# Gated attention, recurrence and spatial-mixing block with a normalised output projection

A Trainium2 kernel in raw Bass, and a series of changes to it. Each change is traced through the code, then its result is given.

The kernel projects 1032 tokens (1024 prompt, 8 sample) through 19 weight tiles in three column groups of 344. Each fp32 product of a projection is built from three float32r products of high and low parts. The tensor engine accumulates in the eight banks of `ps`; the vector engine evacuates the tiles, mostly scaled by `rstdB`, the inverse root mean square of each token. A separate memory projection gives `kv`, scaled by `rstd`, for the attention, while other tiles feed a convolution with a gated scan and a spatial mixing. The mixed result is projected by `w_out`, normalised per token, scaled by `g_post` and added to the input. Each engine runs its own program, and counting semaphores such as `z_done`, `z_used`, `root_done` and `rstdB_done` order every shared buffer and PSUM bank.

## The inputs

The reference program's inputs, by name, type and shape:

~~~text
x_prompt: float32 [1, 1024, 1024]
x_sample: float32 [8, 1, 1024]
mem_prompt: float32 [1, 256, 1024]
cache_mem_k: float32 [1, 8, 256, 4, 64]
cache_mem_v: float32 [1, 8, 256, 4, 64]
state_conv: float32 [1, 8, 3, 384]
state_h: float32 [1, 8, 384]
g_pre: float32 [1, 1024]
g_post: float32 [1, 1024]
w_in: float32 [1, 1024, 2432]
w_out: float32 [1, 1024, 1024]
g_v: float32 [1, 384]
w_s: float32 [1, 4, 128, 128]
b_s: float32 [1, 4, 128]
w_conv: float32 [1, 4, 384]
b_conv: float32 [1, 384]
w_a: float32 [1, 8, 48, 48]
b_a: float32 [1, 384]
w_x: float32 [1, 8, 48, 48]
b_x: float32 [1, 384]
lru_lambda: float32 [1, 384]
g_mem: float32 [1, 1024]
w_mk: float32 [1, 1024, 256]
w_mv: float32 [1, 1024, 256]
~~~

## The kernel

This version passes the check below. Parts that the changes do not touch are left out, as marked.

~~~python
from contextlib import ExitStack
import numpy as np
import concourse.bass as bass
from concourse import mybir
F = mybir.dt.float32
R = mybir.dt.float32r
ALU = mybir.AluOpType
ACT = mybir.ActivationFunctionType
AX = mybir.AxisListType
P = 128
DM = 1024
NT, NS = 1024, 8
TT = NT + NS
KT = DM // P
NG = 3
GN = TT // NG
NCH = NT // P
LASTC = TT - P
WF = 2 * P
NL = 32
EPS = 1e-6
NM, MT = 256, 2
NH, HD = 4, 64
AH, AD = 4, 96
AW = AH * AD
LRU_C = 8.0
T_Q, T_GC, T_XB, T_V, T_GA, T_GB, T_U, N_TILES = 0, 2, 4, 7, 10, 13, 16, 19
ATT0 = 4
PAR = {}
# ... lines 30 to 34 left out
N_PAR = _at
K_ORDER = [3, 4, 5, 6, 7, 0, 1, 2]
MIX_BANKS = (6, 7, 4)
GATE_PAIRS = [(0, 0), (1, 0), (0, 1), (1, 1), (2, 1), (1, 2), (2, 2)]
class Tally:
    def __init__(self, eng, sem):
        self.eng, self.sem, self.base, self.k = eng, sem, 0, 0
    def mark(self, ins):
        ins.then_inc(self.sem, 1)
        self.k += 1
    def wait(self):
        self.eng.wait_ge(self.sem, self.base + self.k)
    def link(self, ins):
        self.mark(ins)
        self.wait()
def build(nc, d):
    with ExitStack() as ctx:
        def sb(name, shape, dt=F):
            return ctx.enter_context(nc.sbuf_tensor(name, shape, dt))
        def sem(name):
            return ctx.enter_context(nc.semaphore(name))
# ... lines 56 to 79 left out
        ps = ctx.enter_context(nc.psum_tensor("ps", [P, 8, 512], F))
        with nc.sbuf_tensor("mixT", [P, KT, TT], F) as mixT, \
             nc.sbuf_tensor("zT", [P, 11, TT], F) as zT, \
             nc.sbuf_tensor("x_ring", [P, 2, TT], F) as x_ring, \
             nc.sbuf_tensor("probsT", [P, TT], F) as probsT:
# ... lines 85 to 89 left out
        def over(name, at, shape):
            nonlocal filled
            if at > filled:
                sb(f"gap_{name}", [P, at - filled])
            filled = at + int(np.prod(shape[1:]))
            return sb(name, shape, R)
# ... lines 96 to 125 left out
        def wo_source(n):
            if n in (0, 1, 7):
                return w_stage[:, n % 7, :]
            return wo_early[:, n - 2, :] if n < 6 else zT[:, 0, 0:DM]
        def pc(name, i=0, n=1):
            return par[:, PAR[name] + i:PAR[name] + i + n]
# ... lines 132 to 184 left out
        def _(sp):
            def load_w(m, slot):
                sp.dma_start(w_stage[:, slot, :], d["w_tiles"][m]).then_inc(w_in[slot], 16)
            def load_cache(n):
                if n >= 6:
                    sp.wait_ge(cache_read, n - 5)
                src = d["kcT"][n] if n < NS else d["vc"][n - NS]
                sp.dma_start(cache_ring[:, n % 6, :], src).then_inc(c_in[n % 6], 16)
# ... lines 193 to 242 left out
            def load_wo(n):
                sp.dma_start(wo_source(n), d["w_out"][K_ORDER[n]]).then_inc(wo_in[n], 16)
# ... lines 245 to 256 left out
            def load_x(c0, slot):
                sp.dma_start(x_ring[:, slot, 0:DM], d["x_all"][bass.ds(c0, P), :]).then_inc(x_in[slot], 16)
# ... lines 259 to 262 left out
            sp.wait_ge(cache_read, 2 * NS)
            sp.dma_start(g_post, d["g_post"].partition_broadcast(P)).then_inc(gpost_in, 16)
            sp.wait_ge(wo_done, 1)
            load_wo(7)
            with sp.Fori(0, 3) as i:
                for v in range(2):
                    u = 1 - v
                    sp.wait_ge(y_ready, i * 2 + (v + 1))
                    sp.dma_start(d["o_y"][bass.ds(i * (2 * P) + v * P, P), :], y_out[:, u, :]).then_inc(y_stored[u], 16)
                    load_x(i * (2 * P) + (2 + v) * P, u)
            sp.wait_ge(ys_ready, 1)
            sp.dma_start(d["o_y"][NT:TT, :], y_s[NL - NS:NL].rearrange("p a b -> p (a b)")).then_inc(ys_stored, 16)
            sp.wait_ge(y_ready, 7)
            sp.dma_start(d["o_y"][6 * P:7 * P, :], y_out[:, 1, :]).then_inc(y_stored[1], 16)
            for n in range(2):
                half = slice(n * 512, (n + 1) * 512)
                sp.wait_ge(y_last, n + 1)
                sp.dma_start(d["o_y"][7 * P:NT, half], y_out[:, 0, half]).then_inc(y_stored[0], 16)
            sp.wait_ge(y_stored[0], 16 * 5)
            sp.wait_ge(y_stored[1], 16 * 4)
# ... lines 283 to 288 left out
        def _(pe):
            def parts(g, slot, k, cols, x, bank):
                wk = slice(k * P, (k + 1) * P)
                for n, (w, xx) in enumerate(((w_hi, x_hi), (w_hi, x_lo), (w_lo, x_hi))):
                    last = pe.matmul(ps[:, bank, 0:GN], w[:, slot, wk], xx[:, k, cols],
                                     start=(x == 0 and n == 0), stop=(x == KT - 1 and n == 2))
                return last
            def gemm(m, g, slot, between=None):
                if g == 0:
                    pe.wait_ge(wlo_done, m + 1)
                pe.wait_ge(z_used, g + 1 if isinstance(m, int) and m == 2 else m * 3 + (g - 2))
                last_use = isinstance(m, int) and m == N_TILES - 1 and g == NG - 1
                for x, k in enumerate(K_ORDER if last_use else range(KT)):
                    last = parts(g, slot, k, slice(g * GN, (g + 1) * GN), x, g)
                    if between and x < KT - 1:
                        between(x)
                    if last_use and x < KT - 1:
                        last.then_inc(x_free, 1)
                last.then_inc(z_done, 1)
            def start_tiles(m, k):
                if m == 0 and k == 0:
                    pe.wait_ge(wfirstlo_done, 1)
                elif (m, k) in ((0, WF // P), (1, 0)):
                    pe.wait_ge(wlo_done, m + 1)
                if m == 0:
                    pe.wait_ge(xlo_done, k + 1)
                for g in range(NG):
                    last = parts(g, m, k, slice(g * GN, (g + 1) * GN), k, 3 * m + g)
                    if k == KT - 1:
                        last.then_inc(z_done, 1)
            for k in range(KT):
                start_tiles(0, k)
                if k in (2, 4, 6):
                    start_tiles(1, k // 2 - 1)
            for k in range(3, KT):
                start_tiles(1, k)
            gemm(2, 0, 0)
            pe.wait_ge(xsum_done, KT - 1)
            pe.wait_ge(const_set, 4)
            pe.wait_ge(z_used, 6)
            for g in range(NG):
                pe.matmul(ps[:, 5 + g, 0:GN], ones[:, :], probs[:, g * GN:(g + 1) * GN],
                          start=True, stop=True).then_inc(rstdp_done, 1)
            gemm(2, 1, 0)
            gemm(2, 2, 0)
            for k in range(KT):
                pe.wait_ge(mlo_done, k // 2 + 1)
                pe.wait_ge(wmlo_done, k // 2 + 1)
                for mt in range(MT):
                    for n, (a, w) in enumerate(((memT_hi, w_mem_hi), (memT_lo, w_mem_hi),
                                                (memT_hi, w_mem_lo))):
                        last = pe.matmul(ps[:, 3 + mt, :], a[:, k, mt * P:(mt + 1) * P], w[:, k, :],
                                         start=(k == 0 and n == 0), stop=(k == KT - 1 and n == 2))
            last.then_inc(kvp_done, 1)
            gemm(3, 0, 1)
            pe.wait_ge(kv_done, 2)
            pe.wait_ge(root_done, 4)
            for t in range(2):
                for mt in range(MT):
                    last = pe.transpose(ps[:, 5, t * NM + mt * P:t * NM + (mt + 1) * P],
                                        kv[:, mt, t * P:(t + 1) * P], ident[:, :])
            last.then_inc(kTp_done, 1)
            gemm(3, 1, 1)
            gemm(3, 2, 1)
            pe.wait_ge(khi_done, 4)
            pe.wait_ge(klo_done, 4)
            pe.wait_ge(vlo_done, 1)
            with pe.Fori(0, 4) as i:
                for u in range(2):
                    m, s = i * 2 + (ATT0 + u), i * 2 + u
                    pe.wait_ge(qc_done, s * 2 + 2)
                    for t in range(2):
                        for hh in range(2):
                            out = ps[:, 3 + hh, t * NM:(t + 1) * NM]
                            pe.matmul(out, q_st[:, u, hh, t, :], k_hh[:, hh, t, :], start=True, stop=False)
                            last = pe.matmul(out, q_st[:, u, hh, t, :], k_ll[:, hh, t, :], start=False, stop=True)
                            if t == 1:
                                last.then_inc(sc_done, 1)
                    gemm(m, 0, u)
                    for b in range(2):
                        pe.wait_ge(p_done, s * 4 + (2 + 2 * b))
                        for n in range(4):
                            last = pe.transpose(ps[:, 5 + b, n * P:(n + 1) * P],
                                                probs[:, (4 * b + n) * P:(4 * b + n + 1) * P], ident[:, :])
# ... lines 373 to 409 left out
            def col0(c):
                return min(c * P, LASTC)
# ... lines 412 to 415 left out
            def v_transpose(c):
                if c == 1:
                    pe.wait_ge(c_done, 8)
                if c >= 2:
                    pe.wait_ge(vt_used, c - 1)
                for j in range(3):
                    last = pe.transpose(ps[:, 6 + c % 2, j * P:(j + 1) * P],
                                        zT[:, 5 + j, col0(c):col0(c) + P], ident[:, :])
                last.then_inc(vt_done, 1)
            for g in range(NG):
                gemm(12, g, 0)
                v_transpose(3 * g)
# ... lines 428 to 430 left out
            def sample_scores(n):
                pe.wait_ge(c_in[n % 6], 16 * (n // 6 + 1))
                for mt in range(MT):
                    for t in range(2):
                        last = pe.matmul(ps[:, 5, mt * 32 + n * NH:mt * 32 + (n + 1) * NH],
                                         cache_ring[:, n % 6, t * NM + mt * P:t * NM + (mt + 1) * P],
                                         qb[:, t, n, :], start=(t == 0), stop=(t == 1))
                last.then_inc(cache_read, 1)
# ... lines 439 to 448 left out
            pe.wait_ge(qb_done, 4)
            for g in range(NG):
                def between(x):
                    if x in (2, 5):
                        sample_scores(3 * g - 1 + x // 3)
# ... lines 454 to 458 left out
            def spatial(c):
                pe.wait_ge(vn_done, c // 4 + 1)
                pe.wait_ge(vt_used if c < 2 else mix_done, 9 if c < 2 else c - 1)
                for h in range(AH):
                    last = pe.matmul(ps[:, 6 + c % 2, h * AD:(h + 1) * AD], wsT[:, h, :],
                                     v_tok[:, c, h * AD:(h + 1) * AD], start=True, stop=True)
                last.then_inc(sp_done, 1)
            pe.wait_ge(w_masked, 1)
            for g in range(NG):
# ... lines 468 to 477 left out
                if g < 2:
                    spatial(3 * g + 2)
            for g in range(NG):
                gemm(15, g, 1)
                if g == 1:
# ... lines 483 to 498 left out
            pe.wait_ge(s3c_done, 1)
            for g in range(NG):
                gemm(16, g, 0)
                pe.wait_ge(a_done, 9)
# ... lines 503 to 508 left out
            def project(c, u, first=False):
                pe.wait_ge(o_done, c + 1)
                for x, k in enumerate(K_ORDER):
                    if first:
                        pe.wait_ge(wo_done, x + 1)
                    for n in range(2):
                        last = product(u, k, n, x)
                last.then_inc(y_done, 1)
            def product(u, k, n, x):
                ok, cols = slice(k * P, (k + 1) * P), slice(n * 512, (n + 1) * 512)
                for part, (o, w) in enumerate(((o_hi, wo_hi), (o_hi, wo_lo), (o_lo, wo_hi))):
                    last = pe.matmul(ps[:, 3 * u + n, :], o[:, u, ok], w[:, k, cols],
                                     start=(x == 0 and part == 0), stop=(x == KT - 1 and part == 2))
                return last
# ... lines 523 to 539 left out
            for n in range(2):
                for x, k in enumerate(K_ORDER):
                    last = product(0, k, n, x)
                last.then_inc(y_half, 1)
        @block.scalar
        def _(act):
            own = Tally(act, act_own)
            def split_w(m, slot, arrived):
                act.wait_ge(w_in[slot], arrived)
                if not isinstance(m, int) or m >= 2:
                    act.wait_ge(z_done, m * 3 + (-3))
                act.activation(w_hi[:, slot, :], w_stage[:, slot, :], ACT.Copy).then_inc(whi_done, 1)
            def split_tile(m):
                split_w(m, m % 2, 16 * (m // 2 + 1))
            act.wait_ge(lam_done, 1)
            act.activation(lt[:, 1, :], lt[:, 0, :], ACT.Exp, scale=-1.0).then_inc(elam_done, 1)
            act.wait_ge(wfirst_in, 16)
            act.activation(w_hi[:, 0, 0:WF], w_stage[:, 0, 0:WF], ACT.Copy).then_inc(wfirsthi_done, 1)
            act.wait_ge(par_in, 16)
            for k in range(KT):
                if k == 1:
                    act.wait_ge(w_in[0], 16)
                    act.activation(w_hi[:, 0, WF:DM], w_stage[:, 0, WF:DM], ACT.Copy).then_inc(whi_done, 1)
                if k == 2:
                    split_tile(1)
                act.wait_ge(xT_in[k], 16)
                act.activation(x_hi[:, k, :], mixT[:, k, :], ACT.Copy, scale=pc("g_pre", k)).then_inc(xhi_done, 1)
            for k in range(KT):
                act.wait_ge(xlo_done, k + 1)
                act.activation(mixT[:, k, :], mixT[:, k, :], ACT.Square).then_inc(xsq_done, 1)
                if k == 3:
                    split_tile(2)
            act.wait_ge(memn_in, 16)
            for mt in range(MT):
                own.link(act.activation(probsT[:, 0:DM], mem_nat[:, mt, :], ACT.Square, accum_out=ssq[:, mt:mt + 1]))
            act.wait_ge(xsum_done, KT - 1)
            for i in range(4):
                kk = slice(2 * i, 2 * i + 2)
                act.wait_ge(memg_done, i + 1)
                act.activation(memT_hi[:, kk, :], memT[:, kk, :], ACT.Copy).then_inc(mhi_done, 1)
                act.wait_ge(wm_in[i], 16)
                act.activation(w_mem_hi[:, kk, :], w_mem[:, kk, :], ACT.Copy).then_inc(mhi_done, 1)
            split_tile(3)
            act.wait_ge(const_set, 5)
            own.wait()
            act.activation(rstd[:, :], ssq[:, :], ACT.Sqrt, scale=1.0 / DM, bias=eps[:, :]).then_inc(root_done, 1)
            for g in range(NG):
                act.wait_ge(rstdp_done, g + 1)
                act.activation(rstdB[:, g * GN:(g + 1) * GN], ps[:, 5 + g, 0:GN], ACT.Sqrt, scale=1.0 / DM,
                               bias=eps[:, :]).then_inc(root_done, 1)
            split_tile(4)
            act.wait_ge(kvp_done, 1)
            act.wait_ge(rstdB_done, 1)
            for mt in range(MT):
                act.activation(kv[:, mt, :], ps[:, 3 + mt, :], ACT.Copy, scale=rstd[:, mt:mt + 1]).then_inc(kv_done, 1)
            act.wait_ge(kv_done, 2)
            act.activation(v_hl[:, :, :, 0:HD], kv[:, :, 256:512].rearrange("p m (h n) -> p m h n", h=NH),
                           ACT.Copy).then_inc(vhi_done, 1)
            def split_q(c0, slot):
                for hh in range(2):
                    r = slice(hh * HD, (hh + 1) * HD)
                    act.activation(q_st[r, slot, hh, :, :], zT[r, 0:2, bass.ds(c0, P)], ACT.Copy).then_inc(qhi_done, 1)
            act.wait_ge(q_done, 2)
            split_q(0, 0)
            act.wait_ge(z_used, 3 * (T_GC + 1))
            act.activation(sig_c[0], mixT[:, 6, :], ACT.Sigmoid).then_inc(gcsig_done, 1)
            act.wait_ge(kTp_done, 1)
            for src in range(2):
                for hh in range(2):
                    r, to = slice(hh * HD, (hh + 1) * HD), (hh + src) % 2
                    act.activation(k_hh[to * HD:(to + 1) * HD, hh, :, :],
                                   ps[r, 5, :].rearrange("p (t n) -> p t n", t=2), ACT.Copy).then_inc(khi_done, 1)
            act.wait_ge(z_used, 3 * (T_GC + 2))
            act.activation(sig_c[1], mixT[:, 7, :], ACT.Sigmoid).then_inc(gcsig_done, 1)
            def attention(s):
                act.wait_ge(negm_done, s + 1)
                for h in range(NH):
                    t, hh = h // 2, h % 2
                    n = hh * 2 + t
                    act.activation(probs[:, h * NM:(h + 1) * NM], ps[:, 3 + hh, t * NM:(t + 1) * NM],
                                   ACT.Exp, bias=negm[:, n:n + 1], scale=HD ** -0.5,
                                   accum_out=sums[:, h:h + 1]).then_inc(p_done, 1)
                for b in range(2):
# ... lines 623 to 635 left out
            def gate_sigmoids(j, g):
                for gate, (dst, bias) in enumerate(((s_r, "b_a"), (s_i, "b_x"))):
                    n = (j * 3 + g) * 2 + gate
                    act.wait_ge(gate_done, n + 1)
                    act.activation(dst[:, g * GN:(g + 1) * GN], ps[:, 3 + n % 3, 0:GN], ACT.Sigmoid,
                                   bias=pc(bias, j)).then_inc(gate_used, 1)
            def decay(j):
                act.wait_ge(gate_used, 6 * (j + 1))
                act.wait_ge(placed, 2 * j)
                act.activation(s_th, s_r, ACT.Tanh, scale=nsp[:, j:j + 1]).then_inc(decay_done, 1)
                act.activation(s_a2, s_r, ACT.Exp, scale=lt[:, 5, j:j + 1]).then_inc(decay_done, 1)
                act.wait_ge(decay_done, 3 * j + 2)
                act.activation(s_r, s_r, ACT.Exp, scale=nsp[:, j:j + 1]).then_inc(decay_done, 1)
            def place(j):
                act.wait_ge(scan_done, 2 * (j + 1))
                act.wait_ge(gate_done, 6 * min(j + 2, 3))
                act.wait_ge(ixc_done, j + 1)
                act.activation(mixT[:, 3 + j, :], s_th, ACT.Copy).then_inc(placed, 1)
                act.activation(h_last[:, j, :], s_th[:, NT - 1:TT], ACT.Copy).then_inc(placed, 1)
            def root_b(j):
                act.wait_ge(rest_done, j + 1)
                act.activation(s_th, s_th, ACT.Sqrt, scale=-1.0).then_inc(root_b_done, 1)
            split_tile(13)
            act.wait_ge(pv_done, NCH)
# ... lines 660 to 665 left out
            act.wait_ge(conv_stored, 48)
            for g in range(NG):
                for c in range(3 * g, 3 * g + 3):
                    if c % 3 == 2:
# ... lines 670 to 679 left out
            act.wait_ge(vsum_done, 9)
            act.activation(rstdv[:, :], ssv[:, :], ACT.Sqrt, scale=1.0 / AD, bias=eps[:, :]).then_inc(vroot_done, 1)
            act.wait_ge(ga_done, 3)
            act.wait_ge(nsp_done, 1)
# ... lines 684 to 691 left out
            act.wait_ge(kv_stored, 16)
            act.activation(p_s, ps[0:32, 5, 0:NM], ACT.Exp, bias=sst[:, 1:2], scale=HD ** -0.5,
                           accum_out=sst[:, 2:3]).then_inc(sp_exp, 1)
            gate_sigmoids(1, 1)
# ... lines 696 to 702 left out
            split_tile(17)
            for g in range(NG):
                act.wait_ge(z_used, 3 * (T_GB + g + 1))
                act.wait_ge(gbm_done, g)
# ... lines 707 to 714 left out
            def split_o(c0, slot):
                act.activation(o_hi[:, slot, :].rearrange("p (k n) -> p k n", k=KT),
                               mixT[:, :, bass.ds(c0, P)], ACT.Copy).then_inc(ohi_done, 1)
            def y_stats(c, u):
                act.wait_ge(y_done, c + 1)
                if not isinstance(c, int) or c > 0:
                    act.wait_ge(ysq_done, c)
                act.activation(probs[:, 0:DM].rearrange("p (a b) -> p a b", a=2), ps[:, 3 * u:3 * u + 2, :],
                               ACT.Square, accum_out=sy[:, u:u + 1]).then_inc(ysq_done, 1)
                act.wait_ge(ysq_done, c + 1)
                act.activation(ry[:, u:u + 1], sy[:, u:u + 1], ACT.Sqrt, scale=1.0 / DM,
                               bias=eps[:, :]).then_inc(yroot_done, 1)
            act.wait_ge(z_done, 3 * (N_TILES - 1))
            act.wait_ge(c_done, NCH)
# ... lines 729 to 752 left out
            act.activation(sy[0:NL, 3:4], sy[0:NL, 2:3], ACT.Sqrt, scale=1.0 / DM,
                           bias=eps[0:NL, :]).then_inc(ysroot_done, 1)
            with act.Fori(0, 3) as i:
                for v in range(2):
# ... lines 757 to 760 left out
            for n in range(2):
                act.wait_ge(y_half, n + 1)
                act.activation(probs[:, n * 512:(n + 1) * 512], ps[:, n, :], ACT.Square,
                               accum_out=sl[:, n:n + 1]).then_inc(ysq_half, 1)
            act.wait_ge(ysq_half, 2)
            act.wait_ge(yms_done, 1)
            act.activation(ry[:, 0:1], sl[:, 1:2], ACT.Sqrt, scale=1.0 / DM, bias=sl[:, 0:1]).then_inc(yroot_done, 1)
        @block.gpsimd
        def _(pool):
            def low_w(m, slot):
                pool.wait_ge(whi_done, m + 1)
                pool.tensor_tensor(w_lo[:, slot, :], w_stage[:, slot, :], w_hi[:, slot, :].bitcast(F),
                                   ALU.subtract).then_inc(wlo_done, 1)
# ... lines 774 to 778 left out
            pool.memset(ones[:, :], 1.0).then_inc(const_set, 1)
            pool.memset(eps[:, :], EPS).then_inc(const_set, 1)
            pool.wait_ge(wlo_done, 2)
            low_w(2, 0)
# ... lines 783 to 804 left out
            def keep_xc(j):
                pool.wait_ge(gate_used, 6 * (j + 1))
                pool.tensor_tensor(s_i, s_i, mixT[:, 3 + j, :], ALU.mult).then_inc(ixc_done, 1)
# ... lines 808 to 816 left out
            for j in range(3):
                pool.wait_ge(ga_done, j + 1)
                pool.tensor_tensor(mixT[:, j, :], mixT[:, j, :], rstdB[:, :], ALU.mult).then_inc(gar_done, 1)
            low_w(16, 0)
            keep_xc(1)
# ... lines 822 to 824 left out
            def low_o(c0, slot):
                pool.tensor_tensor(o_lo[:, slot, :].rearrange("p (k n) -> p k n", k=KT),
                                   mixT[:, :, bass.ds(c0, P)],
                                   o_hi[:, slot, :].bitcast(F).rearrange("p (k n) -> p k n", k=KT),
                                   ALU.subtract).then_inc(o_done, 1)
            def add_x(c, u, arrived):
                pool.wait_ge(y_used, c + 2)
                pool.wait_ge(x_in[u], arrived)
                pool.tensor_tensor(y_out[:, u, :], y_out[:, u, :], x_ring[:, u, 0:DM], ALU.add).then_inc(y_ready, 1)
            pool.wait_ge(ohi_done, 1)
            low_o(0, 1)
# ... lines 836 to 847 left out
        def _(dve):
            own = Tally(dve, dve_own)
            def evac(m, g, dst):
                dve.wait_ge(z_done, m * 3 + (g + 1))
                dve.tensor_tensor(dst, ps[:, g, 0:GN], rstdB[:, g * GN:(g + 1) * GN], ALU.mult).then_inc(z_used, 1)
            def raw(m, g, dst):
                dve.wait_ge(z_done, m * 3 + (g + 1))
                dve.tensor_copy(dst, ps[:, 3 * m + g, 0:GN]).then_inc(z_used, 1)
            def grp(g):
                return slice(g * GN, (g + 1) * GN)
            dve.wait_ge(par_in, 16)
            own.link(dve.tensor_scalar(lt[:, 2, :], pc("lam", 0, 3), -1.0, None, ALU.mult))
            dve.tensor_tensor(lt[:, 0, :], pc("lam", 0, 3), lt[:, 2, :], ALU.max).then_inc(lam_done, 1)
            def low_w(m, cols):
                return dve.tensor_tensor(w_lo[:, m, cols], w_stage[:, m, cols], w_hi[:, m, cols].bitcast(F),
                                         ALU.subtract)
            dve.wait_ge(wfirsthi_done, 1)
            low_w(0, slice(0, WF)).then_inc(wfirstlo_done, 1)
            for k in range(KT):
                if k in (1, 2):
                    dve.wait_ge(whi_done, k)
                    low_w(k - 1, slice(WF, DM) if k == 1 else slice(0, DM)).then_inc(wlo_done, 1)
                dve.wait_ge(xhi_done, k + 1)
                dve.scalar_tensor_tensor(x_lo[:, k, :], mixT[:, k, :], pc("g_pre", k), x_hi[:, k, :].bitcast(F),
                                         ALU.mult, ALU.subtract).then_inc(xlo_done, 1)
            for k in range(1, KT):
                dve.wait_ge(xsq_done, k + 1)
                dve.tensor_tensor(probs[:, :], mixT[:, 0, :] if k == 1 else probs[:, :], mixT[:, k, :],
                                  ALU.add).then_inc(xsum_done, 1)
                if k == 3:
                    for g in range(NG):
                        raw(0, g, zT[:, 0, grp(g)])
                dve.wait_ge(xsum_done, k)
            for g in range(NG):
                raw(1, g, zT[:, 1, grp(g)])
            for i in range(4):
                kk = slice(2 * i, 2 * i + 2)
                dve.wait_ge(memT_in[i], 16)
                dve.tensor_tensor(memT[:, kk, :], memT[:, kk, :],
                                  pc("g_mem", 2 * i, 2).unsqueeze(2).broadcast_to([P, 2, NM]), ALU.mult).then_inc(memg_done, 1)
                dve.wait_ge(mhi_done, 2 * i + 1)
                dve.tensor_tensor(memT_lo[:, kk, :], memT[:, kk, :], memT_hi[:, kk, :].bitcast(F),
                                  ALU.subtract).then_inc(mlo_done, 1)
            dve.wait_ge(root_done, 1)
            dve.reciprocal(rstd[:, :], rstd[:, :]).then_inc(rstdB_done, 1)
            for g in range(NG):
                dve.wait_ge(root_done, g + 2)
                dve.reciprocal(rstdB[:, grp(g)], rstdB[:, grp(g)]).then_inc(rstdB_done, 1)
                dve.wait_ge(rstdB_done, g + 2)
                evac(2, g, mixT[:, 6, grp(g)])
            for tile in (zT[:, 0, :], zT[:, 1, :]):
                dve.tensor_tensor(tile, tile, rstdB[:, :], ALU.mult).then_inc(q_done, 1)
            dve.wait_ge(elam_done, 1)
            own.link(dve.tensor_scalar(lt[:, 3, :], lt[:, 1, :], 2.0, None, ALU.add))
            own.link(dve.reciprocal(lt[:, 4, :], lt[:, 3, :]))
            own.link(dve.tensor_tensor(lt[:, 3, :], lt[:, 4, :], lt[:, 1, :], ALU.mult))
            own.link(dve.tensor_tensor(lt[:, 4, :], lt[:, 3, :], lt[:, 3, :], ALU.mult))
            own.link(dve.tensor_scalar(lt[:, 5, :], lt[:, 4, :], 1.0 / 17, None, ALU.mult))
            for n in range(15, 2, -2):
                own.link(dve.scalar_tensor_tensor(lt[:, 5, :], lt[:, 5, :], 1.0 / n, lt[:, 4, :], ALU.add, ALU.mult))
            own.link(dve.scalar_tensor_tensor(lt[:, 5, :], lt[:, 5, :], 1.0, lt[:, 3, :], ALU.add, ALU.mult))
            own.link(dve.tensor_scalar(lt[:, 2, :], lt[:, 2, :], 0.0, -LRU_C, ALU.max, ALU.mult))
            own.link(dve.scalar_tensor_tensor(nsp[:, :], lt[:, 5, :], -2.0 * LRU_C, lt[:, 2, :], ALU.mult, ALU.add))
            dve.tensor_scalar(lt[:, 5, :], nsp[:, :], 2.0, None, ALU.mult).then_inc(nsp_done, 1)
            dve.wait_ge(vhi_done, 1)
            dve.tensor_tensor(v_hl[:, :, :, HD:2 * HD], kv[:, :, 256:512].rearrange("p m (h n) -> p m h n", h=NH),
                              v_hl[:, :, :, 0:HD].bitcast(F), ALU.subtract).then_inc(vlo_done, 1)
            dve.wait_ge(khi_done, 4)
            for hh in range(2):
                r = slice(hh * HD, (hh + 1) * HD)
                for to in range(2):
                    dve.tensor_tensor(k_ll[to * HD:(to + 1) * HD, hh, :, :], ps[r, 5, :].rearrange("p (t n) -> p t n", t=2),
                                      k_hh[r, hh, :, :].bitcast(F), ALU.subtract).then_inc(klo_done, 1)
            def gate_c(j):
                dve.wait_ge(gcsig_done, j + 1)
                dve.tensor_tensor(mixT[:, 6 + j, :], mixT[:, 6 + j, :], sig_c[j], ALU.mult)
            gate_c(0)
            for g in range(NG):
                evac(3, g, mixT[:, 7, grp(g)])
            dve.wait_ge(const_set, 3)
            dve.wait_ge(q_done, 2)
# ... lines 929 to 932 left out
            def attend(m, s, c0, dst, between=(None,) * 3):
                for hh in range(2):
                    dve.wait_ge(sc_done, s * 2 + (hh + 1))
                    own.mark(dve.tensor_reduce(mx[:, 2 * hh:2 * hh + 2],
                                               ps[:, 3 + hh, :].rearrange("p (t n) -> p t n", t=2), AX.X, ALU.max))
                own.wait()
                dve.tensor_scalar(negm[:, :], mx[:, :], -HD ** -0.5, None, ALU.mult).then_inc(negm_done, 1)
                if between[0]:
                    between[0]()
                evac(m, 0, dst(0))
                for b in range(2):
                    half = slice(b * 512, (b + 1) * 512)
# ... lines 945 to 947 left out
                dve.wait_ge(p_done, s * 4 + 4)
                own.link(dve.reciprocal(rsum[:, :], sums[:, :]))
                if between[1]:
                    between[1]()
                evac(m, 1, dst(1))
                dve.wait_ge(pv_done, s + 1)
                by_head = attn[:, :].rearrange("p (h n) -> p h n", h=NH)
# ... lines 955 to 958 left out
                if between[2]:
                    between[2]()
                evac(m, 2, dst(2))
                dve.wait_ge(attnT_done, s + 1)
                cols = mixT[:, 6:8, bass.ds(c0, P)]
                dve.tensor_tensor(cols, ps[:, 7, 0:256].rearrange("p (t n) -> p t n", t=2), cols,
                                  ALU.mult).then_inc(c_done, 1)
            def convolve(j):
                xb, xc = zT[:, 2 + j, :], mixT[:, 3 + j, :]
                def tap(back):
                    w = pc("w_conv", 4 * j + 3 - back)
                    own.mark(dve.scalar_tensor_tensor(xc[:, back:NT], xb[:, 0:NT - back], w, xc[:, back:NT],
                                                      ALU.mult, ALU.add))
                    return dve.scalar_tensor_tensor(xc[:, NT:TT], pc("st_conv", 24 * j + 8 * (3 - back), 8), w,
                                                    xc[:, NT:TT], ALU.mult, ALU.add)
                def first():
                    dve.wait_ge(z_used, 3 * (T_XB + j + 1))
                    own.link(dve.tensor_scalar(xc, xb, pc("w_conv", 4 * j + 3), pc("b_conv", j), ALU.mult, ALU.add))
                    own.mark(tap(1))
                def second():
                    own.wait()
                    own.mark(tap(2))
                def third():
                    own.wait()
                    tap(3).then_inc(conv_done, 1)
                return first, second, third
            attend(ATT0, 0, 0, lambda g: zT[:, 2, grp(g)], (lambda: gate_c(1), None, None))
            base, per = own.k, 5
            with dve.Fori(0, 2) as i:
# ... lines 988 to 992 left out
            for m in (7, 8, 9):
                attend(m, m - ATT0, (m - ATT0) * P, lambda g: zT[:, m - 2, grp(g)], convolve(m - 7))
            for m in (10, 11):
                attend(m, m - ATT0, (m - ATT0) * P, lambda g: mixT[:, m - 10, grp(g)])
            def gate_a(j):
                dve.wait_ge(gasig_done, j + 1)
                dve.tensor_tensor(mixT[:, j, :], mixT[:, j, :], (zT[:, 9, :], zT[:, 10, :], s_th)[j],
                                  ALU.mult).then_inc(ga_done, 1)
            def v_sums(c):
                dve.wait_ge(vsq_done, c + 1)
                dve.tensor_reduce(ssv[:, 4 * c:4 * c + 4], v_sq[:, c % 4, :].rearrange("p (h n) -> p h n", h=AH),
                                  AX.X, ALU.add).then_inc(vsum_done, 1)
            def rest(j):
                dve.wait_ge(decay_done, 3 * (j + 1))
                dve.scalar_tensor_tensor(s_th, s_a2, 1.0, s_th, ALU.add, ALU.mult).then_inc(rest_done, 1)
            def scan(j):
                dve.wait_ge(root_b_done, j + 1)
                dve.wait_ge(ixc_done, j + 1)
                own.link(dve.tensor_tensor(s_i, s_i, s_th, ALU.mult))
                dve.tensor_tensor_scan(s_th[:, 0:NT], s_r[:, 0:NT], s_i[:, 0:NT], 0.0, ALU.mult, ALU.add).then_inc(scan_done, 1)
                own.link(dve.tensor_tensor(s_th[:, NT:TT], s_r[:, NT:TT], pc("st_h", 8 * j, 8), ALU.mult))
                dve.tensor_tensor(s_th[:, NT:TT], s_th[:, NT:TT], s_i[:, NT:TT], ALU.add).then_inc(scan_done, 1)
# ... lines 1015 to 1023 left out
            for q, (c0, n) in enumerate(((0, 4), (4, 4), (8, 1))):
                vv = v_tok[:, c0:c0 + n, :].rearrange("p c (h n) -> p (c h) n", h=AH)
                dve.tensor_tensor(vv, vv, rstdv[:, 16 * q:16 * q + 4 * n].unsqueeze(2).broadcast_to([P, 4 * n, AD]),
                                  ALU.mult).then_inc(vr_done, 1)
            evac(13, 0, zT[:, 8, grp(0)])
            rest(0)
            evac(13, 1, zT[:, 8, grp(1)])
            scan(0)
            evac(13, 2, zT[:, 8, grp(2)])
            for g in range(NG):
                evac(14, g, zT[:, 9, grp(g)])
                if g == 0:
                    dve.wait_ge(s2_done, 1)
                    own.link(dve.tensor_reduce(sst[:, 0:1], ps[0:32, 5, 0:NM], AX.X, ALU.max))
                    dve.tensor_scalar(sst[:, 1:2], sst[:, 0:1], -HD ** -0.5, None, ALU.mult).then_inc(snegm_done, 1)
                if g == 2:
                    dve.wait_ge(sp_exp, 1)
                    own.link(dve.reciprocal(sst[:, 3:4], sst[:, 2:3]))
                    dve.tensor_scalar(p_s, p_s, sst[:, 3:4], None, ALU.mult).then_inc(sp_norm, 1)
                for c in range(3 * g, 3 * g + 3):
# ... lines 1044 to 1054 left out
            dve.wait_ge(gar_done, 3)
            for g in range(NG):
                evac(15, g, zT[:, 10, grp(g)])
                for c in range(3 * g, 3 * g + 3):
                    dve.wait_ge(mT_done, c + 1)
# ... lines 1060 to 1065 left out
            def times_u(m, g):
                out = mixT[:, m - T_U, grp(g)]
                dve.wait_ge(z_done, 3 * m + g + 1)
                dve.tensor_tensor(out, ps[:, g, 0:GN], out, ALU.mult).then_inc(z_used, 1)
            dve.wait_ge(a_done, 9)
            def close_b(j):
                dve.wait_ge(placed, 2 * (j + 1))
                dve.wait_ge(gbm_done, j + 1)
                dve.tensor_tensor(mixT[:, 3 + j, :], mixT[:, 3 + j, :], zT[:, 8 + j, :], ALU.mult).then_inc(b_done, 1)
            for g in range(NG):
                times_u(16, g)
                dve.wait_ge(gbsig_done, g + 1)
# ... lines 1078 to 1086 left out
            def low_wo(n):
                k = K_ORDER[n]
                dve.wait_ge(wohi_done, n + 1)
                dve.tensor_tensor(wo_lo[:, k, 0:DM], wo_source(n), wo_hi[:, k, 0:DM].bitcast(F),
                                  ALU.subtract).then_inc(wo_done, 1)
# ... lines 1092 to 1106 left out
            def finish(c, u, stored):
                dve.wait_ge(yroot_done, c + 1)
                own.link(dve.reciprocal(ry[:, u:u + 1], ry[:, u:u + 1]))
                if stored is not None:
                    dve.wait_ge(y_stored[u], stored)
                dve.scalar_tensor_tensor(y_out[:, u, :].rearrange("p (a b) -> p a b", a=2), ps[:, 3 * u:3 * u + 2, :],
                                         ry[:, u:u + 1], g_post.rearrange("p (a b) -> p a b", a=2),
                                         ALU.mult, ALU.mult).then_inc(y_used, 1)
            finish(0, 1, None)
            dve.wait_ge(yslo_done, 1)
            dve.tensor_tensor(y_s, ps[0:NL, 6:8, :], probsT[0:NL, 0:DM].rearrange("p (a b) -> p a b", a=2),
                              ALU.add).then_inc(ysum_done, 1)
            dve.wait_ge(ysroot_done, 1)
            own.link(dve.reciprocal(sy[0:NL, 3:4], sy[0:NL, 3:4]))
            own.link(dve.scalar_tensor_tensor(y_s, y_s, sy[0:NL, 3:4], g_post[0:NL].rearrange("p (a b) -> p a b", a=2),
                                              ALU.mult, ALU.mult))
            dve.wait_ge(xs_in, 16)
            dve.tensor_tensor(y_s, y_s, x_s.rearrange("p (a b) -> p a b", a=2), ALU.add).then_inc(ys_ready, 1)
            finish(1, 0, None)
            finish(2, 1, 16)
            base = own.base + own.k
            with dve.Fori(0, 2) as i:
                for v in range(2):
                    own.base, own.k = i * 2 + (base + v), 0
                    finish(i * 2 + (3 + v), v, i * 16 + (16 + 16 * v))
            own.base, own.k = base + 4, 0
            dve.wait_ge(y_stored[0], 16 * 3)
            dve.wait_ge(x_in[0], 16 * 4)
            halves = [slice(n * 512, (n + 1) * 512) for n in range(2)]
            for n in range(2):
                dve.wait_ge(ysq_half, n + 1)
                if n == 0:
                    dve.tensor_scalar(sl[:, 0:1], sl[:, 0:1], 1.0 / DM, EPS, ALU.mult, ALU.add).then_inc(yms_done, 1)
                dve.tensor_tensor(y_out[:, 0, halves[n]], ps[:, n, :], g_post[:, halves[n]], ALU.mult).then_inc(yg_half, 1)
            dve.wait_ge(yroot_done, 8)
            own.link(dve.reciprocal(ry[:, 0:1], ry[:, 0:1]))
            dve.wait_ge(yg_half, 2)
            for n in range(2):
                dve.scalar_tensor_tensor(y_out[:, 0, halves[n]], y_out[:, 0, halves[n]], ry[:, 0:1],
                                         x_ring[:, 0, halves[n]], ALU.mult, ALU.add).then_inc(y_last, 1)
_OUTS = {"o_y": [TT, DM], "o_kv": [P, MT, 512], "o_conv": [P, 3, 3 + NS], "o_st": [P, 72],
         "o_h": [P, 3, 1 + NS], "o_vs": [NS, AW]}
def kernel(**inputs):
    import concourse.bacc as bacc
    from concourse.bass_utils import run_bass_kernel_spmd
    a = {k: np.asarray(v) for k, v in inputs.items()}
    def tiles(w):
        return w.reshape(-1, P, w.shape[-1]).transpose(1, 0, 2)
    def per_part(v):
        return v.reshape(-1, P).T
    x_all = np.concatenate([a["x_prompt"][0], a["x_sample"][:, 0]], axis=0)
    w_in = a["w_in"][0]
    cuts = {"u": 0, "v": AW, "ga": 2 * AW, "xb": 3 * AW, "gb": 4 * AW, "q": 5 * AW, "gc": 5 * AW + 256}
    order = [("q", 2), ("gc", 2), ("xb", 3), ("v", 3), ("ga", 3), ("gb", 3), ("u", 3)]
    cols = np.concatenate([w_in[:, cuts[n]:cuts[n] + P * t] for n, t in order], axis=1)
    w_tiles = cols.reshape(KT, P, N_TILES, P).transpose(2, 1, 0, 3).reshape(N_TILES, P, DM)
    st = a["state_conv"][0].transpose(2, 1, 0).reshape(3, P, 3, NS).transpose(1, 0, 2, 3).reshape(P, 72)
    sh = a["state_h"][0].T.reshape(3, P, NS).transpose(1, 0, 2).reshape(P, 24)
    wc = a["w_conv"][0].T.reshape(3, P, 4).transpose(1, 0, 2).reshape(P, 12)
    par = np.concatenate([per_part(a["g_pre"][0]), per_part(a["g_mem"][0]), wc, per_part(a["b_conv"][0]),
                          per_part(a["b_a"][0]), per_part(a["b_x"][0]), per_part(a["lru_lambda"][0]),
# ... lines 1168 to 1175 left out
    arrays = {
# ... lines 1177 to 1188 left out
        "w_out": a["w_out"][0].reshape(KT, P, DM),
        "g_post": a["g_post"][0],
    }
    nc = bacc.Bacc("TRN2", target_bir_lowering=False, num_devices=1)
    d, feed = {}, {}
    for name, v in arrays.items():
        v = np.ascontiguousarray(v)
        feed["in_" + name] = v
        d[name] = nc.dram_tensor("in_" + name, list(v.shape), F, kind="ExternalInput").ap()
    for name, shape in _OUTS.items():
        d[name] = nc.dram_tensor(name, shape, F, kind="ExternalOutput").ap()
# ... lines 1200 to 1211 left out
~~~

## The check

Each version is built for the chip and then run in the instruction-level simulator with its race detector on. The run must end, and the outputs must be finite and agree with the reference within bounds. A version can fail by a data race (a PSUM bank conflict among them), a semaphore race, a deadlock, NaN or inf, wrong values, a read of memory that it has not written, or a refusal by the build. The simulator fills memory that was never written with NaN and refuses most reads of bytes that still belong to an earlier tile.

## Change 1, to the kernel above

~~~diff
--- before.py
+++ after.py
@@ -342,7 +342,7 @@
             last.then_inc(kvp_done, 1)
             gemm(3, 0, 1)
             pe.wait_ge(kv_done, 2)
-            pe.wait_ge(root_done, 4)
+            pe.wait_ge(root_done, 3)
             for t in range(2):
                 for mt in range(MT):
                     last = pe.transpose(ps[:, 5, t * NM + mt * P:t * NM + (mt + 1) * P],
@@ -581,15 +581,15 @@
                 act.activation(w_mem_hi[:, kk, :], w_mem[:, kk, :], ACT.Copy).then_inc(mhi_done, 1)
             split_tile(3)
             act.wait_ge(const_set, 5)
-            own.wait()
-            act.activation(rstd[:, :], ssq[:, :], ACT.Sqrt, scale=1.0 / DM, bias=eps[:, :]).then_inc(root_done, 1)
             for g in range(NG):
                 act.wait_ge(rstdp_done, g + 1)
                 act.activation(rstdB[:, g * GN:(g + 1) * GN], ps[:, 5 + g, 0:GN], ACT.Sqrt, scale=1.0 / DM,
                                bias=eps[:, :]).then_inc(root_done, 1)
+            own.wait()
+            act.activation(rstd[:, :], ssq[:, :], ACT.Sqrt, scale=1.0 / DM, bias=eps[:, :]).then_inc(root_done, 1)
             split_tile(4)
             act.wait_ge(kvp_done, 1)
-            act.wait_ge(rstdB_done, 1)
+            act.wait_ge(rstdB_done, 4)
             for mt in range(MT):
                 act.activation(kv[:, mt, :], ps[:, 3 + mt, :], ACT.Copy, scale=rstd[:, mt:mt + 1]).then_inc(kv_done, 1)
             act.wait_ge(kv_done, 2)
@@ -888,13 +888,13 @@
                 dve.wait_ge(mhi_done, 2 * i + 1)
                 dve.tensor_tensor(memT_lo[:, kk, :], memT[:, kk, :], memT_hi[:, kk, :].bitcast(F),
                                   ALU.subtract).then_inc(mlo_done, 1)
-            dve.wait_ge(root_done, 1)
+            for g in range(NG):
+                dve.wait_ge(root_done, g + 1)
+                dve.reciprocal(rstdB[:, grp(g)], rstdB[:, grp(g)]).then_inc(rstdB_done, 1)
+                dve.wait_ge(rstdB_done, g + 1)
+                evac(2, g, mixT[:, 6, grp(g)])
+            dve.wait_ge(root_done, 4)
             dve.reciprocal(rstd[:, :], rstd[:, :]).then_inc(rstdB_done, 1)
-            for g in range(NG):
-                dve.wait_ge(root_done, g + 2)
-                dve.reciprocal(rstdB[:, grp(g)], rstdB[:, grp(g)]).then_inc(rstdB_done, 1)
-                dve.wait_ge(rstdB_done, g + 2)
-                evac(2, g, mixT[:, 6, grp(g)])
             for tile in (zT[:, 0, :], zT[:, 1, :]):
                 dve.tensor_tensor(tile, tile, rstdB[:, :], ALU.mult).then_inc(q_done, 1)
             dve.wait_ge(elam_done, 1)
@@ -1134,10 +1134,11 @@
             dve.wait_ge(x_in[0], 16 * 4)
             halves = [slice(n * 512, (n + 1) * 512) for n in range(2)]
             for n in range(2):
-                dve.wait_ge(ysq_half, n + 1)
+                dve.wait_ge(y_half, n + 1)
+                dve.tensor_tensor(y_out[:, 0, halves[n]], ps[:, n, :], g_post[:, halves[n]], ALU.mult).then_inc(yg_half, 1)
                 if n == 0:
+                    dve.wait_ge(ysq_half, 1)
                     dve.tensor_scalar(sl[:, 0:1], sl[:, 0:1], 1.0 / DM, EPS, ALU.mult, ALU.add).then_inc(yms_done, 1)
-                dve.tensor_tensor(y_out[:, 0, halves[n]], ps[:, n, :], g_post[:, halves[n]], ALU.mult).then_inc(yg_half, 1)
             dve.wait_ge(yroot_done, 8)
             own.link(dve.reciprocal(ry[:, 0:1], ry[:, 0:1]))
             dve.wait_ge(yg_half, 2)
~~~

It moves the `rstd` square root and reciprocal behind the three `rstdB` groups, renumbers the `root_done` and `rstdB_done` waits, and has the last tile's `g_post` product wait on `y_half`. Two things are to be checked: whether each renumbered wait covers the buffer it guards, and whether the vector and scalar engines' accesses to `ps[:, n, :]` after `y_half` may run unordered.

On the scalar engine the three `rstdB` square roots now come first and raise `root_done` to 1, 2 and 3; the `rstd` one raises it to 4. That queue is strict FIFO, so `dve.wait_ge(root_done, g + 1)` finds group `g` written, and `rstdB_done` at `g + 1` finds it inverted before `evac(2, g, ...)`. The fourth `rstdB_done` is the reciprocal of `rstd`, which the `kv` copies need. `root_done` at 3 covers the reads of banks 5 to 7. Each wait covers its buffer.

In the last tile the scalar engine runs `act.wait_ge(y_half, n + 1)` and squares `ps[:, n, :]`. The vector engine now runs `dve.wait_ge(y_half, n + 1)` and multiplies the same `ps[:, n, :]`. The tensor engine's first `y_half` increment releases both, and `dve.wait_ge(ysq_half, 1)` stands behind the product.

Each reads 512 fp32, all 2 KiB of bank 0, on 128 partitions. The Trainium skill's PSUM page counts two engines reading one bank and quadrant together as a collision that returns wrong data, so the unordered reads are a data race.

Verdict: it fails with a data race.

Result: the version failed with a data race.

~~~text
PsumBankConflict: PSUM bank conflict (core 0): Activation READ(ps) and the earlier DVE READ(ps) both use PSUM bank 0, partitions 0-31, and nothing orders them: the earlier instruction is DVE instruction #310 and engine Activation is only synchronized with DVE instructions through #307. Two engines may not access one 2048-byte PSUM bank within the same 32-partition quadrant at the same time, reads included and whether or not their bytes overlap (here partitions 0-127 on DVE and 0-127 on Activation): the bank is one single-ported RAM per partition and the hardware does not arbitrate. On trn2 the NEFF runs to completion and NRT reports TRAINIUM_NC_ERROR_TYPE_PSUM_COLLISION (NRT_EXEC_COMPLETED_WITH_ERR, code 1004), a colliding read can return corrupted data and a colliding Activation or DVE write is mostly dropped; measured for every pairing of a PE write, an Activation read or write and a DVE read or write in one block, clean across quadrants and across banks. Order the two with a semaphore wait, or put them on different banks. (neuron-cc's scheduler fences such pairs, in a pass concourse does not run; Tile serializes the accesses to each PSUM bank.)
[cut]
~~~

## Change 2, to the kernel above

~~~diff
--- before.py
+++ after.py
@@ -581,15 +581,15 @@
                 act.activation(w_mem_hi[:, kk, :], w_mem[:, kk, :], ACT.Copy).then_inc(mhi_done, 1)
             split_tile(3)
             act.wait_ge(const_set, 5)
-            own.wait()
-            act.activation(rstd[:, :], ssq[:, :], ACT.Sqrt, scale=1.0 / DM, bias=eps[:, :]).then_inc(root_done, 1)
             for g in range(NG):
                 act.wait_ge(rstdp_done, g + 1)
                 act.activation(rstdB[:, g * GN:(g + 1) * GN], ps[:, 5 + g, 0:GN], ACT.Sqrt, scale=1.0 / DM,
                                bias=eps[:, :]).then_inc(root_done, 1)
+            own.wait()
+            act.activation(rstd[:, :], ssq[:, :], ACT.Sqrt, scale=1.0 / DM, bias=eps[:, :]).then_inc(root_done, 1)
             split_tile(4)
             act.wait_ge(kvp_done, 1)
-            act.wait_ge(rstdB_done, 1)
+            act.wait_ge(rstdB_done, 4)
             for mt in range(MT):
                 act.activation(kv[:, mt, :], ps[:, 3 + mt, :], ACT.Copy, scale=rstd[:, mt:mt + 1]).then_inc(kv_done, 1)
             act.wait_ge(kv_done, 2)
@@ -888,13 +888,13 @@
                 dve.wait_ge(mhi_done, 2 * i + 1)
                 dve.tensor_tensor(memT_lo[:, kk, :], memT[:, kk, :], memT_hi[:, kk, :].bitcast(F),
                                   ALU.subtract).then_inc(mlo_done, 1)
-            dve.wait_ge(root_done, 1)
+            for g in range(NG):
+                dve.wait_ge(root_done, g + 1)
+                dve.reciprocal(rstdB[:, grp(g)], rstdB[:, grp(g)]).then_inc(rstdB_done, 1)
+                dve.wait_ge(rstdB_done, g + 1)
+                evac(2, g, mixT[:, 6, grp(g)])
+            dve.wait_ge(root_done, 4)
             dve.reciprocal(rstd[:, :], rstd[:, :]).then_inc(rstdB_done, 1)
-            for g in range(NG):
-                dve.wait_ge(root_done, g + 2)
-                dve.reciprocal(rstdB[:, grp(g)], rstdB[:, grp(g)]).then_inc(rstdB_done, 1)
-                dve.wait_ge(rstdB_done, g + 2)
-                evac(2, g, mixT[:, 6, grp(g)])
             for tile in (zT[:, 0, :], zT[:, 1, :]):
                 dve.tensor_tensor(tile, tile, rstdB[:, :], ALU.mult).then_inc(q_done, 1)
             dve.wait_ge(elam_done, 1)
~~~

It moves the square root and reciprocal of `rstd` behind those of the three `rstdB` groups, and renumbers the vector engine's waits and the scalar engine's `rstdB_done` wait. Two things are to be checked: whether `root_done` and `rstdB_done` at `g + 1` cover group `g` of `rstdB`, and whether `rstdB_done` at 4 is reachable and means that `rstd` holds its reciprocal.

`rstdp_done` at `g + 1` releases the square root of group `g`, and these three are now issued before that of `rstd`. The Trainium skill's PSUM page gives ScalarE a strict FIFO queue, so `root_done` counts groups 0, 1, 2 and then `rstd`. `dve.wait_ge(root_done, g + 1)` therefore stands behind group `g`'s root. Its reciprocal raises `rstdB_done` to `g + 1`, the value awaited before `evac(2, g, ...)` reads the group. The two `q_done` products read all of `rstdB` behind the wait at 3.

The fourth increment of `rstdB_done` is the reciprocal of `rstd`, issued behind `dve.wait_ge(root_done, 4)`. To reach it the vector engine needs `z_done` at 9, from `gemm(2, 2, 0)`, which the tensor engine runs before the products that raise `kvp_done`. It also needs the fourth square root, whose `own.wait()` asks for the two finished `Square` links and which the scalar engine issues before its own `rstdB_done` wait. Both precede the `kv` copies, so 4 is reached, and `scale=rstd[:, mt:mt + 1]` then reads the reciprocal.

Verdict: it passes the check.

Result: the version passed the check.

## Change 3, to the kernel above

~~~diff
--- before.py
+++ after.py
@@ -342,7 +342,7 @@
             last.then_inc(kvp_done, 1)
             gemm(3, 0, 1)
             pe.wait_ge(kv_done, 2)
-            pe.wait_ge(root_done, 4)
+            pe.wait_ge(root_done, 3)
             for t in range(2):
                 for mt in range(MT):
                     last = pe.transpose(ps[:, 5, t * NM + mt * P:t * NM + (mt + 1) * P],
~~~

It lowers the tensor engine's `root_done` wait before the `kv` transposes from 4 to 3. Two things are to be checked: whether `root_done` at 3 covers the square root that reads bank 5 of `ps`, which the transposes overwrite, and whether the square root that reads bank 7 is ordered before the tensor engine's next write there.

The scalar engine raises `root_done` four times: for `rstd`, then for group 0 of `rstdB` from bank 5, group 1 from bank 6 and group 2 from bank 7. Its queue is strict FIFO, so a count of 3 stands for `rstd`, bank 5 and bank 6. The four transposes write columns 0 to 511 of `ps[:, 5, ...]`, all in bank 5, whose reader made the second increment. The wait at 3 covers it.

Bank 7's reader makes the fourth increment, which the lowered wait no longer names. After the transposes the tensor engine runs `gemm(3, 1, 1)` into bank 1 and `gemm(3, 2, 1)` into bank 2. For `m` of 3 and `g` of 2, `gemm` waits for `z_used` at 3 * 3 + 0 = 9.

Six of those come from `raw` and three from `evac(2, g, ...)`. The ninth is `evac(2, 2, ...)`, issued behind `dve.wait_ge(root_done, g + 2)`, which is 4. Bank 7's square root has thus finished before `gemm(3, 2, 1)` begins, and matmuls run in program order, so every later write to bank 7 follows it.

Verdict: it passes the check.

Result: the version passed the check.
